# Transformer encoder layer with mixed attention, gated recurrence and MLP

A Trainium2 kernel in raw Bass, and a series of changes to it. Each change is traced through the code, then its result is given.

The kernel runs one instruction stream for each engine of one core, and explicit semaphores order every hand-over between them. Inputs and weights arrive by DMA, the weights in granules; each weight granule is split into a high part and a remainder in one of two slots, and `three_passes` multiplies the parts on the tensor engine. The stages run from a normalised input through projections, a recurrence, windowed attention and a second attention over the tiles in `SB`, to group norms, an output product and a feed-forward loop. The eight PSUM banks are reused by all stages, while the scalar and vector engines evacuate them and round operands, and these two and Pool compute exponentials, norms and masks.

## The inputs

The reference program's inputs, by name, type and shape:

~~~text
x: float32 [1, 1024, 1024]
g_pre_mix: float32 [1, 1024]
w_in: float32 [1, 1024, 2304]
conv_w: float32 [1, 4, 512]
conv_b: float32 [1, 512]
lru_wa: float32 [1, 8, 64, 64]
lru_ba: float32 [1, 512]
lru_wx: float32 [1, 8, 64, 64]
lru_bx: float32 [1, 512]
lru_lambda: float32 [1, 512]
swa_sinks: float32 [1, 4]
rel_bias: float32 [32, 4]
g_group: float32 [1, 1024]
w_out: float32 [1, 1024, 1024]
g_post_mix: float32 [1, 1024]
g_pre_mlp: float32 [1, 1024]
w_ff_in: float32 [1, 1024, 4096]
w_ff_out: float32 [1, 4096, 1024]
g_post_mlp: float32 [1, 1024]
~~~

## The kernel

This version passes the check below. Parts that the changes do not touch are left out, as marked.

~~~python
import math
from contextlib import ExitStack
import numpy as np
import concourse.bass as bass
from concourse import mybir
F32 = mybir.dt.float32
F32R = mybir.dt.float32r
U32 = mybir.dt.uint32
ALU = mybir.AluOpType
ACT = mybir.ActivationFunctionType
AX_X = mybir.AxisListType.X
P = 128
BANK = 512
S = 1024
D = 1024
HEAD = 64
CHUNK = 64
DFF = 4 * D
LRU_TILES = 4
EPS = 1e-6
NEG_INF = -1e30
SIGN = 0x80000000
LRU_C = 8.0
CONV_WIDTH = 4
SCALE = 1.0 / math.sqrt(HEAD)
GELU_C = 2.0 * math.sqrt(2.0 / math.pi)
TOK = S // P
KD = D // P
HALVES = S // BANK
GRANULE = 256
IN_COLS = [768, 1024, 1280, 1536, 0, 256, 512, 1792, 2048]
N_IN = len(IN_COLS)
OUT_K = 4
N_OUT = 4
FILL_BANKS = 13
FF_STEP = 512
N_STEPS = DFF // FF_STEP
G0 = N_IN + N_OUT
REL_BUCKETS = 32
REL_SPAN = 3 * CHUNK - 1
def bucket_onehot():
    starts = [0, 1, 2, 3, 4, 5, 6, 7, 8, 12, 16, 23, 32, 46, 64, 91]
    table = np.zeros((REL_BUCKETS, REL_SPAN + 1), np.float32)
    for m in range(REL_SPAN):
        rel = m - (2 * CHUNK - 1)
        bucket = sum(abs(rel) >= s for s in starts) - 1
        table[bucket + (REL_BUCKETS // 2 if rel > 0 else 0), m] = 1.0
    return table
def encoder_layer(nc, x, g_pre_mix, w_in, conv_w, conv_b, lru_wa, lru_ba, lru_wx, lru_bx,
                  lru_lambda, swa_sinks, rel_bias, g_group, w_out, g_post_mix, g_pre_mlp,
                  w_ff_in, w_ff_out, g_post_mlp, onehot, out):
    h_dram = nc.dram_tensor("h_spill", [S, D], F32, kind="Internal").ap()
    rel_dram = nc.dram_tensor("rel_row", [4, REL_SPAN + 1], F32, kind="Internal").ap()
    with ExitStack() as ctx:
        K = 1024
        base = (nc.sbuf_base + 31) // 32 * 32
        ACT_AT, W_AT, STAGE_AT, Y_AT, X_AT, WORK_AT, CONST_AT = (
# ... lines 58 to 60 left out
        def at(name, shape, offset, dt=F32):
            return nc.alloc_sbuf_tensor_at(name, shape, dt, offset=offset)
        def const(name, width):
            t = at(name, [P, width], cursor[0])
            cursor[0] += (4 * width + 31) // 32 * 32
            return t
        def sem(name):
            return ctx.enter_context(nc.semaphore(name))
# ... lines 69 to 121 left out
        sink_e = const("sink_e", 2 * TOK)
        den = const("den", 2 * TOK)
        assert cursor[0] <= nc.sbuf_top
        gate_w = work[:, 5, :].rearrange("p (m c f) -> p m c f", m=2, c=LRU_TILES)
        onehot_c = work[0:REL_BUCKETS, 0, 0:REL_SPAN + 1]
        rel_row = work[0:4, 1, 0:REL_SPAN + 1]
        flip = work[0:CHUNK, 3, 0:P]
        rel_slide = work[0:CHUNK, 2, 0:4 * P].rearrange("p (h k) -> p h k", h=4)
        ps = ctx.enter_context(nc.psum_tensor("ps", [P, 8, BANK], F32))
        x_loaded = [sem(f"x_loaded{i}") for i in range(4)]
        gain_loaded, consts_loaded = sem("gain_loaded"), sem("consts_loaded")
        stage_loaded = [sem(f"stage_loaded{i}") for i in range(2)]
        w_hi_ready, w_lo_ready = sem("w_hi_ready"), sem("w_lo_ready")
        tables_ready, flip_ready = sem("tables_ready"), sem("flip_ready")
        gate_w_zero, gate_w_loaded = sem("gate_w_zero"), sem("gate_w_loaded")
        rel_summed, rel_copied, rel_stored, rel_back = (
            sem("rel_summed"), sem("rel_copied"), sem("rel_stored"), sem("rel_back"))
        band_ready, band_copied = sem("band_ready"), sem("band_copied")
        lam_abs, lam_ln, lam_done = sem("lam_abs"), sem("lam_ln"), sem("lam_done")
# ... lines 141 to 179 left out
        def proj_tile(g, n):
            if g < 4:
                return xr[:, 2 * g + n, :]
            if g < 8:
                return y[:, 2 * (g - 4) + n, :]
            return xr[:, 8 + n, :]
        sq_t = [y[:, 0, :], y[:, 1, :]]
        sk_t = [y[:, 2, :], y[:, 3, :]]
        sv_t = [y[:, 4, :], y[:, 5, :]]
        cq_t = [y[:, 6, :], y[:, 7, :]]
        ck_t, cv_t = xr[:, 8, :], xr[:, 9, :]
        o_t = [work[:, 0, :], work[:, 1, :], *[xr[:, 4 + c, :] for c in range(LRU_TILES)],
               work[:, 2, :], work[:, 3, :]]
        def w_slot(t, slot, kind):
            v = t[:, slot, :]
            return (v.rearrange("p (k n) -> p k n", k=KD) if kind == "in"
                    else v.rearrange("p (k n) -> p k n", k=OUT_K))
        TILE_SETS = ((0, 1), (2, 3), (4, 5), (6, 7))
        N_SETS = len(TILE_SETS)
        GROUPS = ((2, 3, 4, 5), (6, 7), (0, 1))
        Y0 = 6 * TOK
        def banks_out(n):
            return TOK * (n if n <= 2 else 2 * n - 2)
        def tile_copied(g, n):
            return 4 * g + 3 + n
        def slot_free(eng, g, q=None, m=None):
            if q is None:
                if 2 <= g < N_IN + 2:
                    eng.wait_ge(proj_ready, 4 * (g - 1))
                elif g >= N_IN + 2:
                    eng.wait_ge(y_ready, banks_out(g - 1 - N_IN))
            elif m == 1:
                eng.wait_ge(y_ready, Y0 + 16 * q)
# ... lines 213 to 216 left out
        SB = [(p, half, j, max(0, P * j - BANK * half))
              for p in range(2) for half in range(HALVES)
              for j in reversed(range(4 * (half + 1)))]
        def first_of_chain(s):
            return s == 0 or SB[s][:2] != SB[s - 1][:2]
        def last_of_chain(s):
            return s == len(SB) - 1 or SB[s][:2] != SB[s + 1][:2]
        def chain_of(s):
            return 2 * SB[s][0] + SB[s][1]
        def diagonal(s):
            return SB[s][2] * P >= SB[s][1] * BANK
        def masked(eng, s, raw, on_diagonal):
            if diagonal(s):
                eng.wait_ge(on_diagonal, sum(diagonal(r) for r in range(s + 1)))
            else:
                eng.wait_ge(raw, s + 1)
        def carries(s):
            return sum(not last_of_chain(r) for r in range(s + 1))
        def adds(s):
            return sum(not first_of_chain(r) for r in range(s + 1))
        FILL = [([], []) for _ in SB]
        FILL_FROM = 4
        N_EARLY = 0
        k = 0
        for s in range(FILL_FROM, len(SB)):
            for slot in range(2):
                for _ in range(1 + slot):
                    if slot and k == 0 or N_EARLY == FILL_BANKS:
                        break
                    FILL[s][slot].append((N_EARLY, k))
                    k = (k + 1) % OUT_K
                    if k == 0:
                        N_EARLY += 1
                        break
        assert k == 0
        def bank_out(n):
            return 5 if n < N_EARLY else 4 + n % 4
        def early(s):
            return sum(k == OUT_K - 1 for slots in FILL[:s] for slot in slots for _, k in slot)
        MIX_STEPS = (8, 10)
        SPLIT_STEP = next((s for s in range(len(SB)) if early(s) >= TOK), len(SB))
        @block.sync
        def _(sp):
            def half_granule(dst, src, piece, slot):
                if not (isinstance(piece, int) and piece < 2):
                    sp.wait_ge(w_lo_ready, piece - 1)
                sp.dma_start(dst, src).then_inc(stage_loaded[slot], 16)
            def load_in(g, w, col):
                for s in range(2):
                    half_granule(stage[:, s, :].rearrange("p (k n) -> p k n", k=4),
                                 w[BANK * s:BANK * (s + 1), bass.ds(col, GRANULE)]
                                 .rearrange("(k p) n -> p k n", p=P), 2 * g + s, s)
            def load_out(g, w, rows, col):
                for s in range(2):
                    half_granule(stage[:, s, :].rearrange("p (k n) -> p k n", k=2),
                                 w[bass.ds(rows[s], 2 * P), col:col + BANK]
                                 .rearrange("(k p) n -> p k n", p=P), 2 * g + s, s)
            for half in range(2):
                for c in range(2):
                    cols = slice(BANK * c, BANK * (c + 1))
                    sp.dma_start(y[:, 4 * half:4 * half + 4, cols],
                                 x[0, BANK * half:BANK * (half + 1), cols]
                                 .rearrange("(i p) d -> p i d", p=P)).then_inc(x_loaded[2 * half + c], 16)
                load_in(half, w_in[0], IN_COLS[half])
            sp.dma_start(onehot_c, onehot).then_inc(consts_loaded, 16)
            sp.dma_start(rel_c[0:REL_BUCKETS, :], rel_bias).then_inc(consts_loaded, 16)
            with nc.allow_non_contiguous_dma(reason="small vectors of one element a partition"):
                for dst, src in ((g_pre_mlp_c, g_pre_mlp), (g_group_c, g_group)):
                    sp.dma_start(dst[:, :], src[0].rearrange("(k p) -> p k", p=P))\
                        .then_inc(consts_loaded, 16)
                for dst, src in ((conv_b_c, conv_b), (ba_c, lru_ba), (bx_c, lru_bx),
                                 (lam_c, lru_lambda)):
# ... lines 289 to 319 left out
            for i in range(4):
                sp.dma_start(work[:, i, :], x[0, P * (i + 4):P * (i + 5), :])\
                    .then_inc(xb_loaded[1], 16)
            sp.wait_ge(grp_var, 3)
            sp.dma_start(work[:, 4, :], g_post_mix.partition_broadcast(P)).then_inc(rows_loaded, 16)
            load_in(G0, w_ff_in[0], 0)
# ... lines 326 to 349 left out
        N_CONST_LOADS = 10
# ... lines 351 to 353 left out
            def after(ins):
                n[0] += 1
                ins.then_inc(pool_step, 1)
                pool.wait_ge(pool_step, n[0])
# ... lines 358 to 379 left out
            def sum_squares(grp, tiles):
                pool.wait_ge(grp_sq, sum(len(x) for x in GROUPS[:grp + 1]))
                while len(tiles) > 1:
                    for a, b in zip(tiles[0::2], tiles[1::2]):
                        ins = nc.gpsimd.tensor_tensor(a, a, b, ALU.add)
                        if len(tiles) > 2:
                            after(ins)
                    tiles = tiles[0::2]
                ins.then_inc(sq_summed, 1)
# ... lines 389 to 394 left out
            def keep_before(t):
                return nc.gpsimd.affine_select(out=t, in_=t, compare_op=ALU.is_gt, fill=0.0,
                                               base=0, pattern=[[0, 2], [1, P]],
                                               channel_multiplier=-1)
            def weights_mask(s):
                if diagonal(s):
                    b, c0 = s % 2, SB[s][3]
                    pool.wait_ge(w_raw, s + 1)
                    keep_before(sb_w[:, b, :, c0:c0 + P]).then_inc(w_masked, 1)
# ... lines 404 to 424 left out
        @block.tensor
        def _(pe):
            def three_passes(dst, stat, mov, first, last):
                nc.tensor.matmul(dst, stat[0], mov[0], start=first, stop=False)
                nc.tensor.matmul(dst, stat[0], mov[1], start=False, stop=False)
                return nc.tensor.matmul(dst, stat[1], mov[0], start=False, stop=last)
            def turn_inputs(first, half, ks=range(KD)):
                for k in ks:
                    t = KD * half + k
                    if k % 4 == 0 and first == 0:
                        pe.wait_ge(x_loaded[2 * half + k // 4], 16)
                    elif k == 0:
                        pe.wait_ge(h_ready, 4 * (half + 1))
                    if t >= 4:
                        pe.wait_ge(u_lo_ready, first + t - 3)
                    elif first:
                        pe.wait_ge(y_added, Y0 - 3 + t)
                    for i in range(4):
                        mm = nc.tensor.transpose(ps[:, 4 + t % 4, P * i:P * (i + 1)],
                                                 y[:, 4 * half + i, P * k:P * (k + 1)], ident[:, :])
                    mm.then_inc(xt_ready, 1)
            def feature_major(slot, n, half, last_inc, first=None, g=None):
                whi, wlo = w_slot(w_hi, slot, "in"), w_slot(w_lo, slot, "in")
                for k in range(KD):
                    if first is not None:
                        pe.wait_ge(u_lo_ready, first + KD * half + k + 1)
                        if k % 4 == 0:
                            pe.wait_ge(w_lo_ready, 2 * g + k // 4 + 1)
# ... lines 453 to 458 left out
                mm.then_inc(last_inc, 1)
            def first_granule(first, g, inc):
                turn_inputs(first, 0)
                feature_major(g % 2, 0, 0, inc, first, g)
# ... lines 463 to 465 left out
                feature_major(g % 2, 0, 1, inc, first, g)
                pe.wait_ge(rstd_ready, 1 if first == 0 else 2 + N_SETS)
                if first == 0:
                    pe.wait_ge(tables_ready, 1)
# ... lines 470 to 474 left out
                feature_major(g % 2, 1, 1, inc)
            def token_major(slot, a_hi, a_lo, s, ks, bank, first=0, last=OUT_K - 1):
                whi, wlo = w_slot(w_hi, slot, "out"), w_slot(w_lo, slot, "out")
                for k in ks:
                    toks = slice(P * s, P * (s + 1))
                    mm = three_passes(ps[:, bank, :],
                                      (a_hi[:, k, toks], a_lo[:, k, toks]),
                                      (whi[:, k, :], wlo[:, k, :]), k == first, k == last)
                return mm
# ... lines 484 to 501 left out
            for g in range(1, N_IN):
# ... lines 503 to 512 left out
                if 2 <= g < 2 + LRU_TILES:
                    gates(g - 2)
            def group_sums(grp, bank, squares):
                pe.wait_ge(sq_summed, grp + 1)
                for i in range(TOK):
                    mm = nc.tensor.matmul(ps[:, bank, i:i + 1], squares[:, P * i:P * (i + 1)],
                                          ones[:, :], start=i == 0, stop=True,
                                          skip_group_check=True)
                mm.then_inc(grp_sum, 1)
            def turn_v():
                for i in range(TOK):
                    for a in range(2):
                        mm = nc.tensor.transpose(ps[:, 4 + i // 2, 256 * (i % 2) + P * a:
                                                    256 * (i % 2) + P * (a + 1)],
                                                 sv_t[a][:, P * i:P * (i + 1)], ident[:, :])
                mm.then_inc(v_turned, 1)
                for i in range(TOK):
                    if i % 4 == 0:
                        pe.wait_ge(v_copied, i // 4 + 1)
                    mm = nc.tensor.transpose(ps[:, 4 + i // 4, P * (i % 4):P * (i % 4 + 1)],
                                             cv_t[:, P * i:P * (i + 1)], ident[:, :])
                mm.then_inc(v_turned, 1)
            def window_scores(h):
                kv, qt = h // 2, cq_t[h % 2]
                rows = slice(HEAD * kv, HEAD * (kv + 1))
                b = 2 * (h % 2)
                if h == 0:
                    pe.wait_ge(proj_copied, 4 * N_IN)
                if h >= 2:
                    pe.wait_ge(win_max, h - 1)
                for c in range(2 * TOK):
                    i, e = divmod(c, 2)
                    lo = max(0, CHUNK * (c - 1))
                    off = P - min(P, CHUNK * (c + 1) - lo)
                    mm = nc.tensor.matmul(
                        ps[CHUNK * e:CHUNK * (e + 1), b + i // 4,
                           P * (i % 4) + off:P * (i % 4 + 1)],
                        qt[rows, CHUNK * c:CHUNK * (c + 1)], ck_t[rows, lo:CHUNK * (c + 1)],
                        start=True, stop=True)
                mm.then_inc(win_scores, 1)
            def window_turn(h):
                pe.wait_ge(win_probs, h + 1)
                if h == 0:
                    pe.wait_ge(v_copied, 6)
                if h >= 1:
                    pe.wait_ge(win_pt, h)
                for i in range(TOK):
                    mm = nc.tensor.transpose(ps[:, 4 + i // 4, P * (i % 4):P * (i % 4 + 1)],
                                             swa_p[:, h % 2, i, :], ident[:, :])
                mm.then_inc(win_turned, 1)
            def window_out(h):
                pe.wait_ge(win_pt, h + 1)
                if h == 0:
                    pe.wait_ge(cv_shifted, 3)
                    pe.wait_ge(grp_var, 1)
                if h == 2:
                    pe.wait_ge(win_copied, 1)
                kv = h // 2
                for c in range(2 * TOK):
                    i, e = divmod(c, 2)
                    v = cvtok if e else cvshift
                    mm = nc.tensor.matmul(
                        ps[HEAD * (h % 2):HEAD * (h % 2 + 1), 6 + i // 4,
                           P * (i % 4) + CHUNK * e:P * (i % 4) + CHUNK * (e + 1)],
                        v[:, i, HEAD * kv:HEAD * (kv + 1)],
                        swa_pt[:, h % 2, i, CHUNK * e:CHUNK * (e + 1)], start=True, stop=True)
                mm.then_inc(win_out, 1)
            def scores(s):
                p, half, j, c0 = SB[s]
                if s < 2:
                    pe.wait_ge(win_max, 3 + s)
                else:
                    pe.wait_ge(w_raw, s - 1)
                for a in range(2):
                    rows = slice(HEAD * a, HEAD * (a + 1))
                    mm = nc.tensor.matmul(ps[:, 2 * (s % 2) + a, c0:],
                                          sk_t[p][rows, P * j:P * (j + 1)],
                                          sq_t[p][rows, BANK * half + c0:BANK * (half + 1)],
                                          start=True, stop=False, skip_group_check=True)
                mm.then_inc(z_ready, 1)
            window_scores(0)
            window_scores(1)
            turn_v()
            pe.wait_ge(v_copied, 4)
            group_sums(0, 7, xr[:, 0, :])
            window_scores(2)
            window_turn(0)
            window_scores(3)
            window_turn(1)
            window_out(0)
            window_out(1)
            window_turn(2)
            scores(0)
            window_out(2)
            window_turn(3)
            window_out(3)
            def exponents(s):
                c0 = SB[s][3]
                masked(pe, s, log_raw, log_masked)
                if adds(s):
                    pe.wait_ge(carry_added, adds(s))
                for a in range(2):
                    mm = nc.tensor.matmul(ps[:, 2 * (s % 2) + a, c0:], neg_tri[:, :],
                                          sb_l[:, s % 2, a, c0:], start=False, stop=True,
                                          skip_group_check=True)
                mm.then_inc(expo_ready, 1)
# ... lines 619 to 644 left out
            def recurrent_out(n, ks=range(OUT_K)):
                g, s = divmod(n, TOK)
                if s == 0 and ks[0] == 0:
                    pe.wait_ge(w_lo_ready, 2 * (N_IN + g + 1))
                if ks[0]:
                    pass
                elif n == 0:
                    pe.wait_ge(mix_lo, 4)
                    pe.wait_ge(grp_var, 2)
                elif n < N_EARLY:
                    pe.wait_ge(y_added, n)
# ... lines 656 to 684 left out
            for g in range(2, N_OUT):
                slot = (N_IN + g) % 2
                pe.wait_ge(w_lo_ready, 2 * (N_IN + g + 1))
                for s in range(TOK):
                    n = banks_out(g) + 2 * s
# ... lines 690 to 713 left out
                    def bank_free(s):
                        pe.wait_ge(y_added, Y0 + 16 * q + 8 * c + s - 3)
# ... lines 716 to 733 left out
        def _(act):
            n_step = [0]
            def after(ins):
                n_step[0] += 1
                ins.then_inc(act_step, 1)
                act.wait_ge(act_step, n_step[0])
            def split_hi(g, slot, q=None, m=None):
                slot_free(act, g, q, m)
                for s in range(2):
                    act.wait_ge(stage_loaded[s], 16 * (g + 1))
                    nc.scalar.copy(w_hi[:, slot, 1024 * s:1024 * (s + 1)], stage[:, s, :])\
                        .then_inc(w_hi_ready, 1)
            n_squares = [0]
            def squares(i, junk):
                if n_squares[0]:
                    act.wait_ge(sumsq_ready, n_squares[0])
                n_squares[0] += 1
                nc.scalar.activation(junk, y[:, i, :], ACT.Square,
                                     accum_out=sumsq[:, i:i + 1]).then_inc(sumsq_ready, 1)
            def first_rsqrt(cols, used):
                act.wait_ge(sumsq_ready, n_squares[0])
                if used:
                    act.wait_ge(rs0_ready, used)
                    act.wait_ge(rstd_ready, used)
                after(nc.scalar.activation(ln_var[:, cols], sumsq[:, cols], ACT.Ln,
                                           scale=1.0 / D, bias=eps_c[:, :]))
                nc.scalar.activation(rs0[:, cols], ln_var[:, cols], ACT.Exp, scale=-0.5)\
                    .then_inc(rs0_ready, 1)
            def spread_copy():
                act.wait_ge(rs_spread, spread_copy.n)
                nc.scalar.copy(rs_row[:, :], ps[:, 6:8, :].rearrange("p b n -> p (b n)"))\
                    .then_inc(rs_row_ready, 1)
                spread_copy.n += 1
            spread_copy.n = 1
            def group_rsqrt(grp):
                cols = slice(TOK * grp, TOK * (grp + 1))
                act.wait_ge(grp_var, grp + 1)
                after(nc.scalar.activation(ln_var[:, cols], var[:, cols], ACT.Ln))
                nc.scalar.activation(rs0[:, cols], ln_var[:, cols], ACT.Exp, scale=-0.5)\
                    .then_inc(grp_rs0, 1)
            def round_inputs(first, half, gain, ks=range(KD)):
                for k in ks:
                    t = first + KD * half + k
                    act.wait_ge(xt_ready, t + 1)
                    nc.scalar.activation(act_hi[:, k, BANK * half:BANK * (half + 1)],
                                         ps[:, 4 + t % 4, :], ACT.Copy, scale=gain[:, k:k + 1])\
                        .then_inc(u_hi_ready, 1)
            with nc.allow_non_contiguous_dma(reason="one element a partition"):
                act.dma_start(g_pre_mix_c[:, :], g_pre_mix[0].rearrange("(k p) -> p k", p=P))\
                    .then_inc(gain_loaded, 16)
            nc.scalar.preload_act_table_set("natural_log_exp_and_others")
            act.wait_ge(gain_loaded, 16)
            round_inputs(0, 0, g_pre_mix_c)
            split_hi(0, 0)
            act.wait_ge(eps_ready, 1)
            for c in range(2):
                act.wait_ge(x_loaded[c], 16)
            for i in range(4):
                squares(i, work[:, 4, :])
            for c in range(2):
                act.wait_ge(x_loaded[2 + c], 16)
            for i in range(4, TOK):
                squares(i, work[:, 4, :])
            first_rsqrt(slice(0, TOK), 0)
            act.wait_ge(lam_abs, 1)
            after(nc.scalar.activation(lam_t[:, :], lam_t[:, :], ACT.Exp))
            nc.scalar.activation(lam_t[:, :], lam_t[:, :], ACT.Ln, bias=1.0).then_inc(lam_ln, 1)
            round_inputs(0, 1, g_pre_mix_c)
            spread_copy()
            split_hi(1, 1)
            def recurrent(c):
# ... lines 805 to 816 left out
                act.wait_ge(gelu_poly, c + 1)
                nc.scalar.activation(poly, poly, ACT.Sigmoid, scale=GELU_C).then_inc(gelu_sig, 1)
                act.wait_ge(gate_sig, 2 * c + 2)
                nc.scalar.activation(dd, b, ACT.Tanh, scale=decay_c[:, c:c + 1])\
# ... lines 821 to 826 left out
            for g in range(N_IN):
# ... lines 828 to 835 left out
                if g == 3 + LRU_TILES:
                    act.wait_ge(lru_done, LRU_TILES)
                    for c in range(LRU_TILES):
                        nc.scalar.activation(xr[:, c, :], o_t[2 + c], ACT.Square)\
# ... lines 840 to 843 left out
            for b in range(4):
                nc.scalar.copy(vtok[:, 2 * b:2 * b + 2, :], ps[:, 4 + b, :]).then_inc(v_copied, 1)
            act.wait_ge(v_turned, 2)
            for b in range(2):
                nc.scalar.copy(cvtok[:, 4 * b:4 * b + 4, :], ps[:, 4 + b, :]).then_inc(v_copied, 1)
            def window_exp(h):
                b = h % 2
                act.wait_ge(win_max, h + 1)
                for i in range(TOK):
                    ins = nc.scalar.activation(swa_p[:, b, i, :], swa_p[:, b, i, :], ACT.Exp,
                                               bias=m_row[:, TOK * b + i:TOK * b + i + 1],
                                               accum_out=den[:, TOK * b + i:TOK * b + i + 1])
                ins.then_inc(win_exp, 1)
                nc.scalar.activation(sink_e[:, TOK * b:TOK * (b + 1)],
                                     m_row[:, TOK * b:TOK * (b + 1)], ACT.Exp,
                                     bias=sink_c[:, h:h + 1]).then_inc(win_exp, 1)
            window_exp(0)
            window_exp(1)
            group_rsqrt(0)
            for h in range(4):
                act.wait_ge(win_turned, h + 1)
                if h >= 2:
                    act.wait_ge(win_out, h - 1)
                nc.scalar.copy(swa_pt[:, h % 2].rearrange("p i k -> p (i k)"),
                               ps[:, 4:6, :].rearrange("p b n -> p (b n)")).then_inc(win_pt, 1)
                if h < 2:
                    window_exp(h + 2)
                if h % 2:
                    act.wait_ge(win_out, h + 1)
                    nc.scalar.copy(o_t[6 + h // 2], ps[:, 6:8, :].rearrange("p b n -> p (b n)"))\
                        .then_inc(win_copied, 1)
                for k in ((), (), (0, 1), (2, 3))[h]:
                    nc.scalar.activation(f_hi[:, k, :], o_t[2 + k], ACT.Copy,
                                         scale=g_group_c[:, 2 + k:3 + k]).then_inc(mix_hi, 1)
            def weights_exp(s):
                c0 = SB[s][3]
                act.wait_ge(expo_ready, s + 1)
                if s >= 2:
                    act.wait_ge(pv_done, s - 1)
                nc.scalar.activation(sb_w[:, s % 2, :, c0:],
                                     ps[:, 2 * (s % 2):2 * (s % 2) + 2, c0:], ACT.Exp)\
                    .then_inc(w_raw, 1)
            def round_group(k, at_k):
                nc.scalar.activation(act_hi[:, at_k, :], o_t[k], ACT.Copy,
                                     scale=g_group_c[:, k:k + 1]).then_inc(mix_hi, 1)
            def output_copy(s):
                p, half = SB[s][:2]
                act.wait_ge(pv_done, s + 1)
                nc.scalar.copy(o_t[p][:, BANK * half:BANK * (half + 1)], ps[:, 4, :])\
                    .then_inc(o_copied, 1)
            for s in range(len(SB)):
# ... lines 895 to 900 left out
                    weights_exp(s - 1)
                if not first_of_chain(s):
                    c1 = SB[s - 1][3]
                    act.wait_ge(carry_ready, carries(s - 1))
                    if adds(s) > 1:
                        act.wait_ge(carry_added, adds(s) - 1)
                    nc.scalar.copy(sb_carry[:, :, c1:], ps[:, 6:8, c1:]).then_inc(carry_copied, 1)
                if s >= 2 and last_of_chain(s - 2):
                    output_copy(s - 2)
                if s == 1:
                    act.wait_ge(win_copied, 2)
                    for n in range(2):
                        nc.scalar.activation(work[:, 4 + n, :], o_t[6 + n], ACT.Square)\
                            .then_inc(grp_sq, 1)
                if s == 4:
                    group_rsqrt(1)
                if s == SPLIT_STEP:
                    split_hi(N_IN + 2, N_IN % 2)
                if s in MIX_STEPS:
# ... lines 920 to 925 left out
            for n in range(2):
                nc.scalar.activation(work[:, 4 + n, :], o_t[n], ACT.Square).then_inc(grp_sq, 1)
            if SPLIT_STEP == len(SB):
                split_hi(N_IN + 2, N_IN % 2)
# ... lines 930 to 947 left out
            def hidden(q, n):
                act.wait_ge(hid_relu, 4 * q + n + 1)
                act.wait_ge(y_ready, Y0 + 16 * q)
                nc.scalar.activation(f_hi[:, n, :], relu[:, n % 2, :], ACT.Square)\
                    .then_inc(hid_hi, 1)
# ... lines 953 to 974 left out
        def _(dve):
            n_step = [0]
            def after(ins):
                n_step[0] += 1
                ins.then_inc(dve_step, 1)
                dve.wait_ge(dve_step, n_step[0])
            def split_lo(g, slot):
                for s in range(2):
                    dve.wait_ge(w_hi_ready, 2 * g + s + 1)
                    cols = slice(1024 * s, 1024 * (s + 1))
                    nc.vector.tensor_tensor(w_lo[:, slot, cols], stage[:, s, :],
                                            w_hi[:, slot, cols].bitcast(F32), ALU.subtract)\
                        .then_inc(w_lo_ready, 1)
            def newton(cols):
                v, r0, t, r = var[:, cols], rs0[:, cols], rs_t[:, cols], rstd[:, cols]
                after(nc.vector.tensor_tensor(t, r0, r0, ALU.mult))
                after(nc.vector.tensor_tensor(t, t, v, ALU.mult))
                after(nc.vector.tensor_scalar(t, t, -0.5, 1.5, ALU.mult, ALU.add))
                return nc.vector.tensor_tensor(r, r0, t, ALU.mult)
            def rsqrt(cols, ready):
                dve.wait_ge(rs0_ready, ready)
                after(nc.vector.tensor_scalar(var[:, cols], sumsq[:, cols], 1.0 / D, EPS,
                                              ALU.mult, ALU.add))
                newton(cols).then_inc(rstd_ready, 1)
                dve.wait_ge(rstd_ready, ready)
            def group_variance(grp, bank):
                cols = slice(TOK * grp, TOK * (grp + 1))
                dve.wait_ge(grp_sum, grp + 1)
                nc.vector.tensor_scalar(var[:, cols], ps[:, bank, 0:TOK],
                                        1.0 / (P * len(GROUPS[grp])), EPS, ALU.mult, ALU.add)\
                    .then_inc(grp_var, 1)
            def group_rsqrt(grp):
                dve.wait_ge(grp_rs0, grp + 1)
                after(newton(slice(TOK * grp, TOK * (grp + 1))))
            def rest_inputs(first, half, gain, ks=range(KD)):
                for k in ks:
                    t = first + KD * half + k
                    dve.wait_ge(u_hi_ready, t + 1)
                    toks = slice(BANK * half, BANK * (half + 1))
                    nc.vector.scalar_tensor_tensor(
                        out=act_lo[:, k, toks], in0=ps[:, 4 + t % 4, :], scalar=gain[:, k:k + 1],
                        in1=act_hi[:, k, toks].bitcast(F32), op0=ALU.mult, op1=ALU.subtract)\
                        .then_inc(u_lo_ready, 1)
# ... lines 1018 to 1040 left out
                def tap(w):
                    return conv_w_c[:, LRU_TILES * w + c:LRU_TILES * w + c + 1]
# ... lines 1043 to 1050 left out
            def recurrent_input(c):
                a, b, cc, dd, e = (work[:, 0, :], xr[:, c, :], work[:, 1, :], work[:, 2, :],
                                   work[:, 3, :])
                dve.wait_ge(gate_sig, 2 * c + 2)
                after(nc.vector.tensor_tensor(cc, cc, a, ALU.mult))
                dve.wait_ge(decay_ready, 2 * c + 2)
                after(nc.vector.tensor_tensor(e, b, b, ALU.mult))
                nc.vector.scalar_tensor_tensor(out=dd, in0=e, scalar=1.0, in1=dd, op0=ALU.add,
                                               op1=ALU.mult).then_inc(one_minus, 1)
# ... lines 1060 to 1099 left out
            def shift_v():
                dve.wait_ge(v_copied, 6)
                nc.vector.memset(cvshift[0:CHUNK, 0, :], 0.0).then_inc(cv_shifted, 1)
                nc.vector.tensor_copy(cvshift[0:CHUNK, 1:TOK, :], cvtok[CHUNK:P, 0:TOK - 1, :])\
                    .then_inc(cv_shifted, 1)
                nc.vector.tensor_copy(cvshift[CHUNK:P, :, :], cvtok[0:CHUNK, :, :])\
                    .then_inc(cv_shifted, 1)
# ... lines 1107 to 1128 left out
            def window_norm(h):
                b = h % 2
                s = swa_p[:, b]
                d = den[:, TOK * b:TOK * (b + 1)]
                dve.wait_ge(win_exp, 2 * h + 2)
                after(nc.vector.tensor_tensor(d, d, sink_e[:, TOK * b:TOK * (b + 1)], ALU.add))
                after(nc.vector.reciprocal(d, d))
                nc.vector.tensor_tensor(s, s, d.unsqueeze(2).to_broadcast([P, TOK, P]),
                                        ALU.mult).then_inc(win_probs, 1)
            def rest_group(n, k, hi, lo, at_k):
                dve.wait_ge(mix_hi, n + 1)
                nc.vector.scalar_tensor_tensor(
                    out=lo[:, at_k, :], in0=o_t[k], scalar=g_group_c[:, k:k + 1],
                    in1=hi[:, at_k, :].bitcast(F32), op0=ALU.mult, op1=ALU.subtract)\
                    .then_inc(mix_lo, 1)
            def rest_recurrent(k):
                rest_group(k, k + 2, f_hi, f_lo, k)
            window_max(0)
# ... lines 1147 to 1156 left out
            def minus_abs(s):
                c0 = SB[s][3]
                dve.wait_ge(z_ready, s + 1)
                nc.vector.tensor_scalar(sb_e[:, s % 2, :, c0:].bitcast(U32),
                                        ps[:, 2 * (s % 2):2 * (s % 2) + 2, c0:].bitcast(U32),
                                        SIGN, None, ALU.bitwise_or).then_inc(z_abs, 1)
            def recurrent_row(n):
                g, s = divmod(n, TOK)
                dve.wait_ge(y_ready, n + 1)
                dst = (y_early if s < 4 else y)[:, s, BANK * g:BANK * (g + 1)]
                nc.vector.tensor_scalar(dst, ps[:, bank_out(n), :], rstd[:, s:s + 1], None,
                                        ALU.mult).then_inc(y_added, 1)
            minus_abs(0)
            for k in range(LRU_TILES - 1):
                rest_recurrent(k)
            for s in range(len(SB)):
                if s == 1:
                    rest_recurrent(LRU_TILES - 1)
                c0 = SB[s][3]
                dve.wait_ge(sp_ln, s + 1)
                if s >= 2:
                    dve.wait_ge(carry_ready, carries(s - 2))
                    dve.wait_ge(expo_ready, s - 1)
                nc.vector.scalar_tensor_tensor(
                    out=sb_l[:, s % 2, :, c0:], in0=ps[:, 2 * (s % 2):2 * (s % 2) + 2, c0:],
                    scalar=0.0, in1=sb_e[:, s % 2, :, c0:], op0=ALU.max, op1=ALU.add)\
                    .then_inc(log_raw, 1)
# ... lines 1184 to 1211 left out
            def gain_last(gained, row):
                after(nc.vector.tensor_tensor(gained[:, TOK - 1, :], y[:, TOK - 1, :], row,
                                              ALU.mult))
            def norm_set(j, first, gained, gain_done, residual, inc):
                tiles = TILE_SETS[j]
                rsqrt(slice(tiles[0], tiles[-1] + 1), first + j)
                for i in tiles:
                    if i < TOK - 1:
                        dve.wait_ge(gain_done, i + 1)
                    nc.vector.scalar_tensor_tensor(out=y[:, i, :], in0=gained[:, i, :],
                                                   scalar=rstd[:, i:i + 1], in1=residual(i),
                                                   op0=ALU.mult, op1=ALU.add).then_inc(inc, 1)
            def norm_mix(j):
                if j < 3:
                    dve.wait_ge(xb_loaded[j // 2], 64)
                norm_set(j, 2, y_gained, y_gain_done,
                         lambda i: x_again[:, i, :] if i < 4 else work[:, i - 4, :], h_ready)
            def norm_out(j):
                norm_set(j, 3 + N_SETS, out_gained, out_gain_done, lambda i: h_back[:, i, :],
                         out_ready)
            for g in range(2, N_OUT):
                cols = slice(BANK * (g % 2), BANK * (g % 2 + 1))
                for s in range(TOK):
# ... lines 1235 to 1240 left out
                            group_variance(2, 0)
                            group_rsqrt(2)
                        nc.vector.scalar_tensor_tensor(
                            out=y[:, s, cols], in0=ps[:, bank_out(n), :],
                            scalar=rstd[:, TOK * grp + s:TOK * grp + s + 1],
                            in1=(y_early if grp == 1 and s < 4 else y)[:, s, cols],
                            op0=ALU.mult, op1=ALU.add).then_inc(y_added, 1)
                    if g == 3 and s % 2 and s > 1:
                        norm_mix(s // 2 - 1)
                    if g == 2 and s == 4:
                        split_lo(N_IN + 3, (N_IN + 3) % 2)
                    if g == 3 and s == 0:
                        split_lo(G0, G0 % 2)
            dve.wait_ge(rows_loaded, 16)
            dve.wait_ge(y_added, Y0)
            rest_inputs(2 * KD, 0, g_pre_mlp_c, range(4))
            gain_last(y_gained, work[:, 4, :])
            norm_mix(3)
            rest_inputs(2 * KD, 0, g_pre_mlp_c, range(4, KD))
            rest_inputs(2 * KD, 1, g_pre_mlp_c, range(4))
            rsqrt(slice(0, TOK), 2 + N_SETS)
            rest_inputs(2 * KD, 1, g_pre_mlp_c, range(4, KD))
            dve.wait_ge(rs_row_ready, 2)
            dve.wait_ge(h_stored, 16 * TOK)
            def hidden(q, n, start):
                b = n % 2
                dve.wait_ge(hid_ready, 8 * q + 4 * (n // 2) + 3 + n % 2)
                if not (start and n < 2):
                    dve.wait_ge(hid_hi, 4 * q + n - 1)
# ... lines 1270 to 1308 left out
                        norm_out(s // 2 - 1)
            mlp_step(0, start=True)
            with dve.Fori(1, N_STEPS - 1) as q:
                mlp_step(q)
            dve.wait_ge(rows_loaded, 32)
            mlp_step(N_STEPS - 1, last=True)
            dve.wait_ge(y_added, Y0 + 16 * N_STEPS)
            gain_last(out_gained, work[:, 4, :])
            norm_out(3)
INPUTS = ["x", "g_pre_mix", "w_in", "conv_w", "conv_b", "lru_wa", "lru_ba", "lru_wx", "lru_bx",
          "lru_lambda", "swa_sinks", "rel_bias", "g_group", "w_out", "g_post_mix", "g_pre_mlp",
          "w_ff_in", "w_ff_out", "g_post_mlp"]
def kernel(**inputs):
    import concourse.bacc as bacc
    from concourse.bass_utils import run_bass_kernel_spmd
    nc = bacc.Bacc("TRN2", target_bir_lowering=False, num_devices=1)
    arrays, args = {}, []
    for name in [*INPUTS, "onehot"]:
        a = bucket_onehot() if name == "onehot" else np.ascontiguousarray(inputs[name])
        arrays[f"in_{name}"] = a
        args.append(nc.dram_tensor(f"in_{name}", a.shape, mybir.dt.from_np(a.dtype),
                                   kind="ExternalInput").ap())
    out = nc.dram_tensor("out", (1, S, D), F32, kind="ExternalOutput").ap()
# ... lines 1332 to 1335 left out
~~~

## The check

Each version is built for the chip and then run in the instruction-level simulator with its race detector on. The run must end, and the outputs must be finite and agree with the reference within bounds. A version can fail by a data race (a PSUM bank conflict among them), a semaphore race, a deadlock, NaN or inf, wrong values, a read of memory that it has not written, or a refusal by the build. The simulator fills memory that was never written with NaN and refuses most reads of bytes that still belong to an earlier tile.

## Change 1, to the kernel above

This one passes the check and is taken as given; some later changes start from it.

~~~diff
--- before.py
+++ after.py
@@ -128,7 +128,7 @@
         flip = work[0:CHUNK, 3, 0:P]
         rel_slide = work[0:CHUNK, 2, 0:4 * P].rearrange("p (h k) -> p h k", h=4)
         ps = ctx.enter_context(nc.psum_tensor("ps", [P, 8, BANK], F32))
-        x_loaded = [sem(f"x_loaded{i}") for i in range(4)]
+        x_loaded = [sem(f"x_loaded{i}") for i in range(2)]
         gain_loaded, consts_loaded = sem("gain_loaded"), sem("consts_loaded")
         stage_loaded = [sem(f"stage_loaded{i}") for i in range(2)]
         w_hi_ready, w_lo_ready = sem("w_hi_ready"), sem("w_lo_ready")
@@ -194,7 +194,7 @@
             v = t[:, slot, :]
             return (v.rearrange("p (k n) -> p k n", k=KD) if kind == "in"
                     else v.rearrange("p (k n) -> p k n", k=OUT_K))
-        TILE_SETS = ((0, 1), (2, 3), (4, 5), (6, 7))
+        TILE_SETS = ((0, 1), (2, 3), (4, 5), (6,), (7,))
         N_SETS = len(TILE_SETS)
         GROUPS = ((2, 3, 4, 5), (6, 7), (0, 1))
         Y0 = 6 * TOK
@@ -240,7 +240,7 @@
         k = 0
         for s in range(FILL_FROM, len(SB)):
             for slot in range(2):
-                for _ in range(1 + slot):
+                for _ in range(2 if slot == 0 or s % 3 else 1):
                     if slot and k == 0 or N_EARLY == FILL_BANKS:
                         break
                     FILL[s][slot].append((N_EARLY, k))
@@ -272,11 +272,9 @@
                                  w[bass.ds(rows[s], 2 * P), col:col + BANK]
                                  .rearrange("(k p) n -> p k n", p=P), 2 * g + s, s)
             for half in range(2):
-                for c in range(2):
-                    cols = slice(BANK * c, BANK * (c + 1))
-                    sp.dma_start(y[:, 4 * half:4 * half + 4, cols],
-                                 x[0, BANK * half:BANK * (half + 1), cols]
-                                 .rearrange("(i p) d -> p i d", p=P)).then_inc(x_loaded[2 * half + c], 16)
+                for i in range(4 * half, 4 * half + 4):
+                    sp.dma_start(y[:, i, :], x[0, P * i:P * (i + 1), :])\
+                        .then_inc(x_loaded[half], 16)
                 load_in(half, w_in[0], IN_COLS[half])
             sp.dma_start(onehot_c, onehot).then_inc(consts_loaded, 16)
             sp.dma_start(rel_c[0:REL_BUCKETS, :], rel_bias).then_inc(consts_loaded, 16)
@@ -431,8 +429,8 @@
             def turn_inputs(first, half, ks=range(KD)):
                 for k in ks:
                     t = KD * half + k
-                    if k % 4 == 0 and first == 0:
-                        pe.wait_ge(x_loaded[2 * half + k // 4], 16)
+                    if k == 0 and first == 0:
+                        pe.wait_ge(x_loaded[half], 64)
                     elif k == 0:
                         pe.wait_ge(h_ready, 4 * (half + 1))
                     if t >= 4:
@@ -596,16 +594,12 @@
             pe.wait_ge(v_copied, 4)
             group_sums(0, 7, xr[:, 0, :])
             window_scores(2)
-            window_turn(0)
             window_scores(3)
-            window_turn(1)
-            window_out(0)
-            window_out(1)
-            window_turn(2)
-            scores(0)
-            window_out(2)
-            window_turn(3)
-            window_out(3)
+            for h in range(4):
+                if h == 3:
+                    scores(0)
+                window_turn(h)
+                window_out(h)
             def exponents(s):
                 c0 = SB[s][3]
                 masked(pe, s, log_raw, log_masked)
@@ -786,12 +780,9 @@
             round_inputs(0, 0, g_pre_mix_c)
             split_hi(0, 0)
             act.wait_ge(eps_ready, 1)
-            for c in range(2):
-                act.wait_ge(x_loaded[c], 16)
             for i in range(4):
                 squares(i, work[:, 4, :])
-            for c in range(2):
-                act.wait_ge(x_loaded[2 + c], 16)
+            act.wait_ge(x_loaded[1], 64)
             for i in range(4, TOK):
                 squares(i, work[:, 4, :])
             first_rsqrt(slice(0, TOK), 0)
@@ -866,13 +857,13 @@
                     act.wait_ge(win_out, h - 1)
                 nc.scalar.copy(swa_pt[:, h % 2].rearrange("p i k -> p (i k)"),
                                ps[:, 4:6, :].rearrange("p b n -> p (b n)")).then_inc(win_pt, 1)
-                if h < 2:
-                    window_exp(h + 2)
                 if h % 2:
                     act.wait_ge(win_out, h + 1)
                     nc.scalar.copy(o_t[6 + h // 2], ps[:, 6:8, :].rearrange("p b n -> p (b n)"))\
                         .then_inc(win_copied, 1)
-                for k in ((), (), (0, 1), (2, 3))[h]:
+                if h < 2:
+                    window_exp(h + 2)
+                for k in (range(2) if h == 1 else (h,) if h > 1 else ()):
                     nc.scalar.activation(f_hi[:, k, :], o_t[2 + k], ACT.Copy,
                                          scale=g_group_c[:, 2 + k:3 + k]).then_inc(mix_hi, 1)
             def weights_exp(s):
@@ -1247,16 +1238,17 @@
                             op0=ALU.mult, op1=ALU.add).then_inc(y_added, 1)
                     if g == 3 and s % 2 and s > 1:
                         norm_mix(s // 2 - 1)
-                    if g == 2 and s == 4:
-                        split_lo(N_IN + 3, (N_IN + 3) % 2)
                     if g == 3 and s == 0:
                         split_lo(G0, G0 % 2)
+                if g == 2:
+                    split_lo(N_IN + 3, (N_IN + 3) % 2)
             dve.wait_ge(rows_loaded, 16)
             dve.wait_ge(y_added, Y0)
             rest_inputs(2 * KD, 0, g_pre_mlp_c, range(4))
             gain_last(y_gained, work[:, 4, :])
             norm_mix(3)
             rest_inputs(2 * KD, 0, g_pre_mlp_c, range(4, KD))
+            norm_mix(4)
             rest_inputs(2 * KD, 1, g_pre_mlp_c, range(4))
             rsqrt(slice(0, TOK), 2 + N_SETS)
             rest_inputs(2 * KD, 1, g_pre_mlp_c, range(4, KD))
@@ -1315,6 +1307,7 @@
             dve.wait_ge(y_added, Y0 + 16 * N_STEPS)
             gain_last(out_gained, work[:, 4, :])
             norm_out(3)
+            norm_out(4)
 INPUTS = ["x", "g_pre_mix", "w_in", "conv_w", "conv_b", "lru_wa", "lru_ba", "lru_wx", "lru_bx",
           "lru_lambda", "swa_sinks", "rel_bias", "g_group", "w_out", "g_post_mix", "g_pre_mlp",
           "w_ff_in", "w_ff_out", "g_post_mlp"]
~~~

## Change 2, to the kernel above

~~~diff
--- before.py
+++ after.py
@@ -857,6 +857,9 @@
                 nc.scalar.activation(sink_e[:, TOK * b:TOK * (b + 1)],
                                      m_row[:, TOK * b:TOK * (b + 1)], ACT.Exp,
                                      bias=sink_c[:, h:h + 1]).then_inc(win_exp, 1)
+            def round_recurrent(k):
+                nc.scalar.activation(f_hi[:, k, :], o_t[2 + k], ACT.Copy,
+                                     scale=g_group_c[:, 2 + k:3 + k]).then_inc(mix_hi, 1)
             window_exp(0)
             window_exp(1)
             group_rsqrt(0)
@@ -872,9 +875,9 @@
                     act.wait_ge(win_out, h + 1)
                     nc.scalar.copy(o_t[6 + h // 2], ps[:, 6:8, :].rearrange("p b n -> p (b n)"))\
                         .then_inc(win_copied, 1)
-                for k in ((), (), (0, 1), (2, 3))[h]:
-                    nc.scalar.activation(f_hi[:, k, :], o_t[2 + k], ACT.Copy,
-                                         scale=g_group_c[:, 2 + k:3 + k]).then_inc(mix_hi, 1)
+                if h == 2:
+                    round_recurrent(0)
+                    round_recurrent(1)
             def weights_exp(s):
                 c0 = SB[s][3]
                 act.wait_ge(expo_ready, s + 1)
@@ -907,6 +910,8 @@
                     nc.scalar.copy(sb_carry[:, :, c1:], ps[:, 6:8, c1:]).then_inc(carry_copied, 1)
                 if s >= 2 and last_of_chain(s - 2):
                     output_copy(s - 2)
+                if s < 2:
+                    round_recurrent(2 + s)
                 if s == 1:
                     act.wait_ge(win_copied, 2)
                     for n in range(2):
@@ -1167,11 +1172,11 @@
                 nc.vector.tensor_scalar(dst, ps[:, bank_out(n), :], rstd[:, s:s + 1], None,
                                         ALU.mult).then_inc(y_added, 1)
             minus_abs(0)
-            for k in range(LRU_TILES - 1):
+            for k in range(2):
                 rest_recurrent(k)
             for s in range(len(SB)):
-                if s == 1:
-                    rest_recurrent(LRU_TILES - 1)
+                if s in (1, 2):
+                    rest_recurrent(s + 1)
                 c0 = SB[s][3]
                 dve.wait_ge(sp_ln, s + 1)
                 if s >= 2:
~~~

The change moves the rounding of recurrent tiles 2 and 3 into steps 0 and 1 of the scalar loop, and their remainders into vector steps 1 and 2. Two things are to be checked: whether `mix_hi` and `mix_lo` count tiles in the order `rest_group` and `recurrent_out` assume, and whether each `mix_hi` wait in the vector loop is met by scalar work that needs no later vector step.

The scalar engine calls `round_recurrent` for 0 and 1 at `h == 2`, for 2 in step 0 and for 3 in step 1, so `mix_hi` reaches 1, 2, 3, 4 in tile order. `rest_recurrent(k)` calls `rest_group` with `n` equal to `k` and waits for `mix_hi` at `k + 1`, which matches. `round_group` also counts on `mix_hi`, but `MIX_STEPS` holds 8 and 10. The vector engine raises `mix_lo` to 2 before its loop, to 3 in step 1 and to 4 in step 2. `recurrent_out` for `n == 0` waits for 4, and `FILL_FROM` places it in step 4.

Vector step 1 needs `mix_hi` 3, from scalar step 0, where `s - 1` and `s - 2` do not exist and no carry is copied. Vector step 2 needs `mix_hi` 4, from scalar step 1. Ahead of that call stand `weights_exp(0)`, which needs `expo_ready` 1, and the carry copy, which needs `carry_ready` 1. Both belong to tile 0, whose logarithms vector step 0 writes. Neither asks for vector step 2, so both waits are met.

Verdict: it passes the check.

Result: the version passed the check.

## Change 3, on top of change 1

~~~diff
--- before.py
+++ after.py
@@ -272,9 +272,11 @@
                                  w[bass.ds(rows[s], 2 * P), col:col + BANK]
                                  .rearrange("(k p) n -> p k n", p=P), 2 * g + s, s)
             for half in range(2):
-                for i in range(4 * half, 4 * half + 4):
-                    sp.dma_start(y[:, i, :], x[0, P * i:P * (i + 1), :])\
-                        .then_inc(x_loaded[half], 16)
+                for c in range(2):
+                    cols = slice(BANK * c, BANK * (c + 1))
+                    sp.dma_start(y[:, 4 * half:4 * half + 4, cols],
+                                 x[0, BANK * half:BANK * (half + 1), cols]
+                                 .rearrange("(i p) d -> p i d", p=P)).then_inc(x_loaded[half], 16)
                 load_in(half, w_in[0], IN_COLS[half])
             sp.dma_start(onehot_c, onehot).then_inc(consts_loaded, 16)
             sp.dma_start(rel_c[0:REL_BUCKETS, :], rel_bias).then_inc(consts_loaded, 16)
@@ -429,8 +431,8 @@
             def turn_inputs(first, half, ks=range(KD)):
                 for k in ks:
                     t = KD * half + k
-                    if k == 0 and first == 0:
-                        pe.wait_ge(x_loaded[half], 64)
+                    if k % 4 == 0 and first == 0:
+                        pe.wait_ge(x_loaded[half], 16 * (k // 4 + 1))
                     elif k == 0:
                         pe.wait_ge(h_ready, 4 * (half + 1))
                     if t >= 4:
@@ -780,9 +782,10 @@
             round_inputs(0, 0, g_pre_mix_c)
             split_hi(0, 0)
             act.wait_ge(eps_ready, 1)
+            act.wait_ge(x_loaded[0], 32)
             for i in range(4):
                 squares(i, work[:, 4, :])
-            act.wait_ge(x_loaded[1], 64)
+            act.wait_ge(x_loaded[1], 32)
             for i in range(4, TOK):
                 squares(i, work[:, 4, :])
             first_rsqrt(slice(0, TOK), 0)
~~~

The change loads each half of `x` as two column blocks that both increment `x_loaded[half]`, and waits for 16 or 32 on it. Two things are to be checked: whether `x_loaded[half]` at 16 proves that the columns transposed for `k` below 4 have landed in `y`, and whether the scalar waits for 32 cover every row that `squares` reads.

For `half` 0 the SP queue issues two DMAs, `c` 0 and `c` 1, with no wait between them, and both carry `.then_inc(x_loaded[half], 16)`. Each spans 128 partitions. The Trainium skill, page "DMA: Bandwidth & Descriptors", says that such a DMA runs on 16 engines that finish independently, each adding 1, and that early completions of a second DMA on the same semaphore can fill the first one's count.

Eight engines of block 0 and eight of block 1 therefore make 16, while half of block 0 is still missing. At `k == 0` the tensor engine waits for `16 * (k // 4 + 1)`, which is 16, and then transposes columns that only block 0 fills. The value 16 does not say which DMA reached it.

The scalar waits for 32 equal the sum of both DMAs of a half, so they cover all 1024 columns of rows 0 to 3 and 4 to 7; the wait at `k` 4 is also 32. `x_loaded[1]` at 16 has the same flaw, but half 0 is turned first. The wait on `x_loaded[0]` is a semaphore race, and on a chip the transposes could read stale columns.

Verdict: it fails with a semaphore race.

Result: the version failed with a semaphore race.

~~~text
SemaphoreRace: PE (I-497) waits for semaphore $100 x_loaded0 >= 16, which can be met by SP (I-107) (incremented it to 16) and also by SP (I-108) (incremented it to 32): on hardware the wait may pass after either.
~~~

## Change 4, on top of change 1

~~~diff
--- before.py
+++ after.py
@@ -128,7 +128,7 @@
         flip = work[0:CHUNK, 3, 0:P]
         rel_slide = work[0:CHUNK, 2, 0:4 * P].rearrange("p (h k) -> p h k", h=4)
         ps = ctx.enter_context(nc.psum_tensor("ps", [P, 8, BANK], F32))
-        x_loaded = [sem(f"x_loaded{i}") for i in range(2)]
+        x_loaded = [sem(f"x_loaded{i}") for i in range(4)]
         gain_loaded, consts_loaded = sem("gain_loaded"), sem("consts_loaded")
         stage_loaded = [sem(f"stage_loaded{i}") for i in range(2)]
         w_hi_ready, w_lo_ready = sem("w_hi_ready"), sem("w_lo_ready")
@@ -272,9 +272,11 @@
                                  w[bass.ds(rows[s], 2 * P), col:col + BANK]
                                  .rearrange("(k p) n -> p k n", p=P), 2 * g + s, s)
             for half in range(2):
-                for i in range(4 * half, 4 * half + 4):
-                    sp.dma_start(y[:, i, :], x[0, P * i:P * (i + 1), :])\
-                        .then_inc(x_loaded[half], 16)
+                for c in range(2):
+                    cols = slice(BANK * c, BANK * (c + 1))
+                    sp.dma_start(y[:, 4 * half:4 * half + 4, cols],
+                                 x[0, BANK * half:BANK * (half + 1), cols]
+                                 .rearrange("(i p) d -> p i d", p=P)).then_inc(x_loaded[2 * half + c], 16)
                 load_in(half, w_in[0], IN_COLS[half])
             sp.dma_start(onehot_c, onehot).then_inc(consts_loaded, 16)
             sp.dma_start(rel_c[0:REL_BUCKETS, :], rel_bias).then_inc(consts_loaded, 16)
@@ -429,8 +431,8 @@
             def turn_inputs(first, half, ks=range(KD)):
                 for k in ks:
                     t = KD * half + k
-                    if k == 0 and first == 0:
-                        pe.wait_ge(x_loaded[half], 64)
+                    if k % 4 == 0 and first == 0:
+                        pe.wait_ge(x_loaded[2 * half + k // 4], 16)
                     elif k == 0:
                         pe.wait_ge(h_ready, 4 * (half + 1))
                     if t >= 4:
@@ -780,9 +782,12 @@
             round_inputs(0, 0, g_pre_mix_c)
             split_hi(0, 0)
             act.wait_ge(eps_ready, 1)
+            for c in range(2):
+                act.wait_ge(x_loaded[c], 16)
             for i in range(4):
                 squares(i, work[:, 4, :])
-            act.wait_ge(x_loaded[1], 64)
+            for c in range(2):
+                act.wait_ge(x_loaded[2 + c], 16)
             for i in range(4, TOK):
                 squares(i, work[:, 4, :])
             first_rsqrt(slice(0, TOK), 0)
~~~

The change loads each half of `x` as two column blocks, gives each block its own `x_loaded` semaphore, and waits for 16 on each. Two things are to be checked: whether `x_loaded[2 * half + k // 4]` at 16 covers the columns of `y` that `turn_inputs` transposes for that `k`, and whether the scalar waits before `squares` cover both column blocks of every row read.

Four DMAs fill `y`, and each has its own semaphore `x_loaded[2 * half + c]` with a single increment of 16, so 16 is that semaphore's whole total and means that the one block has landed. Block `c` 0 holds columns 0 to 511 and block 1 holds 512 to 1023. `turn_inputs` reads `y[:, 4 * half + i, P * k:P * (k + 1)]`. For `k` 0 to 3 this ends at column 511 and `k // 4` is 0; for `k` 4 to 7 it lies in block 1 and `k // 4` is 1. The waits stand at `k` 0 and 4, ahead of the transposes that need them. With `first` nonzero the `elif` still waits on `h_ready` at `k == 0`.

`squares(i, ...)` reads all 1024 columns of `y[:, i, :]`. The scalar engine waits for semaphores 0 and 1 before rows 0 to 3, and for 2 and 3 before rows 4 to 7, so both blocks of every row are covered. These waits can be met: between the two halves SP issues only pieces 0 and 1, which `half_granule` sends without waiting.

Verdict: it passes the check.

Result: the version passed the check.

## Change 5, to the kernel above

~~~diff
--- before.py
+++ after.py
@@ -538,6 +538,8 @@
                 b = 2 * (h % 2)
                 if h == 0:
                     pe.wait_ge(proj_copied, 4 * N_IN)
+                if h == 1:
+                    pe.wait_ge(v_copied, 6)
                 if h >= 2:
                     pe.wait_ge(win_max, h - 1)
                 for c in range(2 * TOK):
@@ -553,7 +555,7 @@
             def window_turn(h):
                 pe.wait_ge(win_probs, h + 1)
                 if h == 0:
-                    pe.wait_ge(v_copied, 6)
+                    pe.wait_ge(grp_var, 1)
                 if h >= 1:
                     pe.wait_ge(win_pt, h)
                 for i in range(TOK):
@@ -564,7 +566,6 @@
                 pe.wait_ge(win_pt, h + 1)
                 if h == 0:
                     pe.wait_ge(cv_shifted, 3)
-                    pe.wait_ge(grp_var, 1)
                 if h == 2:
                     pe.wait_ge(win_copied, 1)
                 kv = h // 2
@@ -577,6 +578,16 @@
                         v[:, i, HEAD * kv:HEAD * (kv + 1)],
                         swa_pt[:, h % 2, i, CHUNK * e:CHUNK * (e + 1)], start=True, stop=True)
                 mm.then_inc(win_out, 1)
+            window_scores(0)
+            turn_v()
+            window_scores(1)
+            group_sums(0, 4, xr[:, 0, :])
+            window_scores(2)
+            for h in range(4):
+                window_turn(h)
+                window_out(h)
+                if h == 0:
+                    window_scores(3)
             def scores(s):
                 p, half, j, c0 = SB[s]
                 if s < 2:
~~~

The change adds a sequence of window calls before `scores`, with `group_sums` for group 0 in bank 4, and moves the `v_copied` and `grp_var` waits. Two things are to be checked: whether the tensor engine issues each window step as often as the waiters on `win_scores`, `win_out` and `grp_sum` count, and whether `group_variance` reads the bank that `group_sums` fills.

The diff adds calls before `scores` and removes none of those after it. The tensor engine thus issues all four heads' window steps twice, and `group_sums` twice for group 0. `win_scores` and `win_out` would reach 8 for four heads, and group 0 alone would raise `grp_sum` to 2, group 1's value. That is a fault, but the second round stands behind `window_out(0)`, which needs `win_pt` 1, and the scalar engine runs `group_rsqrt(0)` before raising that.

The first `group_sums(0, 4, xr[:, 0, :])` fills `ps[:, 4, 0:8]` and raises `grp_sum` to 1. No vector line changes, so group 0's variance still reads bank 7, which the kernel's own `group_sums(0, 7, xr[:, 0, :])` fills. Columns 0 to 7 of bank 7 then hold `turn_v`'s transpose of `sv_t[0][:, 768:896]`: `window_scores` uses banks 0 to 3, and `window_turn(0)` waits for `grp_var`.

Those are signed projections. Divided by 512 with `EPS` added, about half stay negative in `var`, and `ACT.Ln` of a negative number is NaN.

Verdict: it produces NaN or inf.

Result: the version produced NaN or inf.

~~~text
NonfiniteError: dt.float32@var_96_set:[[24, 128], [1, 8]]_acted has 517 nan elements, 50.48828125%
~~~
